# A change to a kernel

A Trainium2 kernel in raw Bass. Each change is traced through the code before it is run; then its result is given, and at the end why.

## The inputs

From the reference program:

~~~python
D_MODEL = 1024
BATCH = 1
SEQ = 256
DEPTH = 2
GRID_W = 64
CTX_LEN = 256
N_EVEN = (DEPTH + 1) // 2
N_ODD = DEPTH // 2
N_MOD = 9
D_FF = 2816
EPS = 1e-6
CONV_DIM = D_MODEL // 2
CONV_WIDTH = 31
CONV_PAD = (CONV_WIDTH - 1) // 2
HEAD_DIM = 64
ATT_HEADS = 8
ATT_KV_HEADS = 2
ATT_GROUP = ATT_HEADS // ATT_KV_HEADS
ATT_DIM = ATT_HEADS * HEAD_DIM
KV_DIM = ATT_KV_HEADS * HEAD_DIM
WINDOW = 128
BLOCK = 128
ROPE_BASE = 10000.0
ROPE_FREQS = HEAD_DIM // 4
Q_OFF = 2 * CONV_DIM
K_OFF = Q_OFF + ATT_DIM
V_OFF = K_OFF + KV_DIM
EVEN_IN = V_OFF + KV_DIM
EVEN_MIX = CONV_DIM + ATT_DIM
ML_HEADS = 4
ML_HEAD_DIM = D_MODEL // ML_HEADS
ML_DIM = ML_HEADS * ML_HEAD_DIM
ML_CHUNK = 128
ODD_IN = 4 * ML_DIM + 4 * ML_HEADS
FORGET_BIAS = 3.0
kernel_name = "hybrid_conv_swa_mlstm_dit_prefix"
_drawn_inputs = setup_inputs
def setup_inputs(seed: int = 0) -> dict:
    key = jax.random.key(seed)
    ks = iter(jax.random.split(key, 32))
    f32 = jnp.float32
    D = D_MODEL
    def nrm(shape, s):
        return jax.random.normal(next(ks), shape, f32) * s
    def gain(shape):
        return 1.0 + nrm(shape, 0.02)
    gate_offset = jnp.tile(jnp.repeat(jnp.array([0.0, FORGET_BIAS], f32), ML_HEADS), 2)
    return {
        "x": nrm((BATCH, SEQ, D), 1.0),
        "c": nrm((BATCH, D), 1.0),
        "ctx": nrm((BATCH, CTX_LEN, D), 1.0),
        "c_ctx": nrm((D,), 1.0),
        "mod_w": nrm((DEPTH, D, N_MOD * D), 0.5 * D ** -0.5),
        "mod_b": nrm((DEPTH, N_MOD * D), 0.02),
        "ffn1_norm": gain((DEPTH, D)),
        "ffn1_w_gu": nrm((DEPTH, D, 2 * D_FF), D ** -0.5),
        "ffn1_w_d": nrm((DEPTH, D_FF, D), D_FF ** -0.5),
        "mix_norm": gain((DEPTH, D)),
        "ffn2_norm": gain((DEPTH, D)),
        "ffn2_w_gu": nrm((DEPTH, D, 2 * D_FF), D ** -0.5),
        "ffn2_w_d": nrm((DEPTH, D_FF, D), D_FF ** -0.5),
        "ev_w_in": nrm((N_EVEN, D, EVEN_IN), D ** -0.5),
        "ev_conv_w": nrm((N_EVEN, CONV_WIDTH, CONV_DIM), CONV_WIDTH ** -0.5),
        "ev_conv_b": nrm((N_EVEN, CONV_DIM), 0.02),
        "ev_conv_ln_g": gain((N_EVEN, CONV_DIM)),
        "ev_conv_ln_b": nrm((N_EVEN, CONV_DIM), 0.02),
        "ev_sink": nrm((N_EVEN, ATT_HEADS), 0.5),
        "ev_w_out": nrm((N_EVEN, EVEN_MIX, D), EVEN_MIX ** -0.5),
        "od_w_in": nrm((N_ODD, D, ODD_IN), D ** -0.5),
        "od_b_gate": gate_offset[None] + nrm((N_ODD, 4 * ML_HEADS), 0.3),
        "od_norm_g": gain((N_ODD, ML_DIM)),
        "od_w_out": nrm((N_ODD, ML_DIM, D), ML_DIM ** -0.5),
        "final_norm": gain((D,)),
    }
def setup_inputs(seed=0):
    import zlib
    import numpy as np
    out = dict(_drawn_inputs(seed))
    spreads = {}
    factors = {'ffn1_norm': 8.0,
     'mix_norm': 6.194,
     'ffn2_norm': 8.0,
     'ev_conv_b': 29.833,
     'ev_conv_ln_g': 52.407,
     'ev_conv_ln_b': 48.128,
     'ev_sink': 8.0,
     'od_norm_g': 64.0,
     'final_norm': 8.192}
    for name, (base, spread) in spreads.items():
        noise = np.random.default_rng([zlib.crc32(name.encode()), seed]).standard_normal(out[name].shape)
        drawn = base * np.exp(spread * noise) if base else spread * noise
        out[name] = __import__('jax').numpy.asarray(drawn.astype(out[name].dtype))
    for name, factor in factors.items():
        out[name] = (out[name] * factor).astype(out[name].dtype)
    return out
~~~

## The kernel

This version passes the check below. Parts that the changes do not touch are left out, as marked.

~~~python
from contextlib import ExitStack
import numpy as np
import concourse.bass as bass
from concourse import mybir
P = 128
D = 1024
KT = D // P
LAT = 256
TOK = 2 * LAT
FF = 2816
FT = FF // P
PARTS = (12, 10)
# ... lines 13 to 16 left out
CT = 4
HD = 64
# ... lines 19 to 21 left out
HM = 4
DH = 256
GRID_W = 64
ROPE_FREQS = 16
NVEC = 9
JOBS = 2 * NVEC
# ... lines 28 to 30 left out
UNIT = 2048
# ... lines 32 to 37 left out
COLS = {}
# ... lines 39 to 52 left out
        for part, n in zip("AB", PARTS):
# ... lines 54 to 65 left out
def build(nc, t, out):
    U, SIZE = schedule()
    NU = len(SIZE)
    with ExitStack() as ctx:
        def sb(name, shape, dt=F32, scope=ctx):
            return scope.enter_context(nc.sbuf_tensor(name, shape, dt))
        def sem(name):
            return ctx.enter_context(nc.semaphore(name))
        xT = sb("xT", [P, KT, TOK])
        hn_hi = sb("hn_hi", [P, KT, TOK], F32R)
        hn_lo = sb("hn_lo", [P, KT, TOK], F32R)
        raw = sb("raw", [P, 2, UNIT])
        w_hi = sb("w_hi", [P, 2, UNIT], F32R)
        w_lo = sb("w_lo", [P, 2, UNIT], F32R)
        gact = sb("gact", [P, 2, TOK])
        prod = sb("prod", [P, 2, TOK])
        t_ring = sb("t_ring", [P, 2, TOK])
        sq = sb("sq", [P, 2, TOK])
        acc = sb("acc", [P, TOK])
        sd = sb("sd", [P, TOK])
        rstd = sb("rstd", [P, TOK])
        inv = sb("inv", [P, 2, 4])
        eps = sb("eps", [P, 1])
# ... lines 89 to 95 left out
        modT = sb("modT", [P, JOBS, KT, 2])
        mat = {n: mats[:, i, :] for i, n in enumerate(MATS)}
        ident, ones = mat["ident"], mat["ones"]
# ... lines 99 to 124 left out
        GATE = {n: gates[:, i] for i, n in enumerate(
            ("li", "f", "abs", "exp", "ln", "lf", "b", "end", "a", "amax", "cmax", "m", "mm", "mq", "arg", "val"))}
        ps = ctx.enter_context(nc.psum_tensor("ps", [P, 8, TOK], F32))
        unit_in = [sem("unit_in0"), sem("unit_in1")]
        hi_made = sem("hi_made")
        lo_made = sem("lo_made")
        unit_mm = sem("unit_mm")
        unit_evac = sem("unit_evac")
        gate_made = sem("gate_made")
        a_hi_made = sem("a_hi_made")
        a_made = sem("a_made")
# ... lines 136 to 141 stand in the diff
        rstd_mm = sem("rstd_mm")
        t_made = sem("t_made")
        hn_hi_made = sem("hn_hi_made")
        hn_made = sem("hn_made")
        c_loaded = sem("c_loaded")
# ... lines 147 to 223 left out
        y_made = sem("y_made")
# ... lines 225 to 230 left out
        W = [TOK] * 5 + [LAT] * 2
# ... lines 232 to 238 left out
        def bank(u, j=0):
# ... lines 240 to 246 left out
        def tokens(s):
            return slice(s * LAT, (s + 1) * LAT)
        def pairs(eng, n, body, first=False):
            lo = 1 if first else 0
            if first:
                body(0, False)
            if n - 1 > lo:
                with eng.Fori(lo, n - 1) as r:
# ... lines 255 to 262 stand in the diff
        for _n in range(10):
            TAP_ORDER += [(2, 2 * _n), (0, 21 + _n), (2, 2 * _n + 1), (1, 21 + _n)]
        TAP_ORDER += [(2, _n) for _n in range(20, CONV_W)]
        TAPS = len(TAP_ORDER)
        TAP_AT = {tap: n for n, tap in enumerate(TAP_ORDER)}
# ... lines 268 to 271 left out
        def diag_place(n):
            q = n % DIAGS
            return (acc, sd, rstd)[q // 4][:, q % 4 * P:(q % 4 + 1) * P]
# ... lines 275 to 315 left out
        def _(sp):
            def load(u0, j, r, src, n):
# ... lines 318 to 320 left out
                else:
                    sp.wait_ge(lo_made, u - 1)
                sp.dma_start(raw[:, (u0 + j) % 2, 0:n], src).then_inc(unit_in[(u0 + j) % 2], 16)
            sp.dma_start(c_in, t["c_in"]).then_inc(c_loaded, 16)
            for i in range(4):
                sp.dma_start(xT[:, 2 * i:2 * i + 2], t["xT"][:, 2 * i:2 * i + 2]).then_inc(x_in[i], 16)
# ... lines 327 to 341 left out
            def ffn(f, name):
                at = 0
# ... lines 344 to 355 left out
            sp.wait_ge(unit_mm, U["ev_in"])
# ... lines 357 to 370 left out
            for k in range(KT):
                sp.wait_ge(y_made, k + 1)
                sp.dma_start(out[:, k, :], t_ring[:, k % 2, 0:LAT]).then_inc(y_out[k % 2], 16)
# ... lines 374 to 376 left out
        def _(pool):
# ... lines 378 to 390 left out
            pool.wait_ge(rstd_mm, 2)
            for n in range(CONV_W):
                if n >= DIAGS:
                    pool.wait_ge(turned_tap, n - DIAGS + 1)
                pool.tensor_scalar(diag_place(n), ident, col("conv_w", n * CT + 3), None, ALU.mult).then_inc(diag_ready, 1)
# ... lines 396 to 399 left out
        def _(pe):
# ... lines 401 to 407 left out
            def begin(u, static=True):
                pe.wait_ge(lo_made, u + 1)
                if not static or u >= 2:
                    pe.wait_ge(unit_evac, u - 1)
            def unit(u0, r, nb, nk, w, operand, at, ready=None):
# ... lines 413 to 419 left out
                last.then_inc(unit_mm, 1)
# ... lines 421 to 429 left out
            def block_columns(b):
                pe.wait_ge(mod_row, b + 1)
                if b >= 2:
                    pe.wait_ge(mod_made, b - 1)
                for m in range(2):
                    last = pe.matmul(ps[:, VECTOR_BANKS[b % 2], 2 * m:2 * m + 2], mrows[:, b % 2, m * P:(m + 1) * P],
                                     sel[:, 8:10], start=True, stop=True)
                last.then_inc(mod_tr, 1)
            def idle_turns(count):
                pe.wait_ge(idle_made, 1)
                for _ in range(count):
                    pe.matmul(ps[:, 7, :], t_ring[:, 0, 0:P], t_ring[:, 0, :], start=True, stop=True)
            def keep_busy(n, count):
                u = LATE_UNIT[n] - 1
                pe.wait_ge(lo_made, u + 1)
# ... lines 445 to 475 stand in the diff
                order += [(j, k) for j in range(2) for k in range(side(w), KT)]
# ... lines 477 to 492 stand in the diff
                    pe.wait_ge(hn_made, k + 1)
                    for b in range(2):
                        o = b * KT * P + k * P
                        last = three(ps[:, bank(u, b), :], weights(u, o, o + P), (hn_hi[:, k, :], hn_lo[:, k, :]),
                                     k == 0, k == KT - 1)
                        if b == 0 and k + 3 < KT:
                            block_products(k + 3)
                    if k + 3 < KT:
                        block_columns(k + 3)
                last.then_inc(unit_mm, 1)
                unit(u + 1, 0, 2, KT, TOK, (hn_hi, hn_lo), lambda b, k: b * KT * P + k * P)
            def ffn(name, f, n, w):
                done = ABASE[name]
                for part, nf in zip("AB", PARTS):
                    up, down = U[f"{name}up{part}"], U[f"{name}down{part}"]
# ... lines 508 to 569 left out
            last.then_inc(unit_mm, 1)
            def score(j, h2):
                tt, s, qt = ATT[j]
                if h2 == 0 and j == 1:
                    pe.wait_ge(unit_evac, E + 6)
# ... lines 575 to 597 left out
            def values(tt, s):
# ... lines 599 to 602 left out
                else:
                    pe.wait_ge(unit_evac, E + 7)
# ... lines 605 to 609 left out
            def conv_turn(n):
                if n == 0:
                    pe.wait_ge(unit_evac, E + 7)
# ... lines 613 to 636 left out
            last.then_inc(unit_mm, 1)
# ... lines 638 to 651 left out
            pe.wait_ge(unit_evac, U["ev_out"])
            for i in range(2):
                u = U["ev_out"] + i
                pe.wait_ge(lo_made, u + 1)
# ... lines 656 to 665 left out
            for i in range(2):
# ... lines 667 to 673 left out
                last.then_inc(unit_mm, 1)
# ... lines 675 to 682 left out
            begin(u)
            BEHIND = 3
            for step in range(KT + BEHIND):
                if step < KT:
                    k = step
                    pe.wait_ge(hn_made, KT * 4 + k + 1)
                    last = three(ps[0:16, bank(u), :], weights(u, k * 16, (k + 1) * 16),
                                 (hn_hi[:, k, :], hn_lo[:, k, :]), k == 0, k == KT - 1)
                    if k == KT - 1:
                        last.then_inc(unit_mm, 1)
# ... lines 693 to 699 stand in the diff
                                     weights(u + 1, k * DH, (k + 1) * DH), k == 0, k == KT - 1)
                    if k == 6:
                        pe.wait_ge(gate_rows, 1)
                        for i in range(4):
                            turned = pe.transpose(ps[:, bank(u), i * 16:(i + 1) * 16],
                                                  gact[0:16, 0, i * P:(i + 1) * P], ident[0:16, 0:16])
                        turned.then_inc(gates_mm, 1)
            last.then_inc(unit_mm, 1)
# ... lines 708 to 721 left out
            def state_up(n, to):
                s, d, h = STATES[n]
                pe.wait_ge(wk_made, n + 1)
                pe.wait_ge(unit_evac, U["od_in"] + 2 * h + 2)
# ... lines 726 to 729 left out
            def turn_keys(h, to):
                pe.wait_ge(unit_evac, U["od_in"] + 2 * h + 1)
# ... lines 732 to 736 left out
            def scores_of(h, to):
                pe.wait_ge(kT_made, h + 1)
                pe.wait_ge(unit_evac, U["od_in"] + 8 + h + 1)
# ... lines 740 to 755 left out
            def slot(n, i):
# ... lines 757 to 767 left out
            def spread_rows(a, b):
                for i in range(a, b):
                    pe.wait_ge(diag_made, i + 1)
                    pe.matmul(ps[:, 4 + i % 2, :], ones, sq[:, i % 2, :], start=True, stop=True).then_inc(diag_mm, 1)
            for n in range(1, 8):
                u = U["od_in"] + n
                begin(u)
                for i in range(4):
# ... lines 776 to 779 left out
                    if i == 3:
                        last.then_inc(unit_mm, 1)
# ... lines 782 to 804 left out
            for n in range(8, 16):
# ... lines 806 to 813 left out
                last.then_inc(unit_mm, 1)
# ... lines 815 to 832 left out
        def _(act):
            linked = [0]
            def link(ins):
                linked[0] += 1
                ins.then_inc(link_s, 1)
                act.wait_ge(link_s, linked[0])
            def head(u0, r, n):
                u = u0 + 2 * r
                act.wait_ge(unit_in[u0 % 2], 16 * (u0 // 2 + 1) + 16 * r)
                if not (isinstance(r, int) and u < 2):
                    act.wait_ge(unit_mm, u - 1)
                act.activation(w_hi[:, u0 % 2, 0:n], raw[:, u0 % 2, 0:n], ACT.Copy).then_inc(hi_made, 1)
# ... lines 845 to 872 stand in the diff
                else:
                    place = sq[:, d0 % 2, 0:w]
                    if not isinstance(r, int) or d0 + 2 * r > 2:
                        act.wait_ge(sq_added, ADDS * n + d0 + 2 * r - 2)
                act.activation(place, xT[:, d0 + 2 * r, 0:w], ACT.Square).then_inc(sq_made, 1)
            def ffn(name, f, n, w):
                tile = 0
                for part, nf in zip("AB", PARTS):
                    up, down = U[f"{name}up{part}"], U[f"{name}down{part}"]
                    a0 = ABASE[name] + tile
                    def pair(r, end):
                        first = isinstance(r, int) and r == 0
                        for j in range(2):
# ... lines 886 to 889 left out
                            act.wait_ge(unit_mm, up + j + 2 * r + 1)
                            act.activation(gact[:, j, 0:w], ps[:, bank(up + j, 0), 0:w], ACT.Silu).then_inc(gate_made, 1)
                            act.wait_ge(unit_evac, up + j + 2 * r + 1)
                            act.activation(a_hi[:, j + 2 * r, 0:w], prod[:, j, 0:w], ACT.Copy).then_inc(a_hi_made, 1)
                        if first and name == "f0" and part == "A":
                            act.wait_ge(c_rows_in, 16)
                            act.activation(c_row, c_row, ACT.Silu).then_inc(c_rows_made, 1)
                    act.preload_act_table(ACT.Silu)
                    pairs(act, nf // 2, pair, name == "f0" and part == "A")
                    tile += nf
                    def down_pair(r, end):
                        first = isinstance(r, int) and r == 0
                        for j in range(2):
                            if not end:
# ... lines 904 to 912 stand in the diff
            for d in range(KT):
                act.wait_ge(x_in[d // 2], 16)
                square_tile(0, d, 0, TOK)
            act.preload_act_table(ACT.Sqrt)
            def block_rows(b):
# ... lines 918 to 920 left out
                act.activation(mrows[:, b % 2, :], ps[:, BLOCK_BANKS[b % 2], 0:LAT], ACT.Copy).then_inc(mod_row, 1)
            norm_sqrt(0)
# ... lines 923 to 937 left out
            for c in range(2):
                head_of(E + c + 2)
                act.wait_ge(unit_mm, E + c + 1)
                act.activation(gact[:, c % 2, :], ps[:, bank(E + c, 1), :], ACT.Sigmoid).then_inc(gate_made, 1)
            for n in range(2):
                head_of(E + 4 + n)
                act.wait_ge(unit_mm, E + 3 + n)
                for b in range(2):
                    act.activation(qk[:, 2 * n + b, :], ps[:, bank(E + 2 + n, b), :], ACT.Copy).then_inc(qk_raw, 1)
            act.wait_ge(unit_mm, E + 5)
            act.activation(qk[:, CT, :], ps[:, bank(E + 4), :], ACT.Copy).then_inc(qk_raw, 1)
            act.activation(gact[:, 0, :], ps[:, bank(E + 4, 1), :], ACT.Copy).then_inc(v_rows, 1)
            head_of(E + 6)
            act.wait_ge(v_mm, 1)
            act.activation(v_att[:].rearrange("p a b -> p (a b)"), ps[:, 5, :], ACT.Copy).then_inc(v_made, 1)
            def gate_of(c):
                act.wait_ge(unit_mm, E + 4 + c)
                act.activation(t_ring[:, c % 2, :], ps[:, bank(E + 3 + c, 1), :], ACT.Sigmoid).then_inc(gate_made, 1)
# ... lines 956 to 958 left out
            def expo(j):
# ... lines 960 to 963 left out
                for h2 in range(2):
                    i = 2 * j + h2
                    src = gact[:, h2, :] if s == 0 else score_place(s)[:, h2, :]
                    act.activation(weight_place(s)[:, h2, :], src, ACT.Exp, bias=att_cols[:, 1, i:i + 1],
                                   scale=HD ** -0.5, accum_out=att_cols[:, 2, i:i + 1])
                for h2 in range(2):
                    i = 2 * j + h2
                    last = act.activation(att_cols[:, 3, i:i + 1], col("sink", tt + 4 * h2), ACT.Exp,
                                          bias=att_cols[:, 1, i:i + 1])
# ... lines 973 to 980 left out
            def turned(j):
# ... lines 982 to 986 left out
                act.activation(turned_place(s)[:, :, :, qt * P:(qt + 1) * P],
                               ps[:, 6:8, 0:n * P].rearrange("p h (k q) -> p h k q", q=P), ACT.Copy).then_inc(pT_made, 1)
            def att_head(g):
                act.wait_ge(pv_mm, g + 1)
                act.activation(hn_hi[:, CT + g // 2, tokens(g % 2)], ps[:, 0, 0:LAT], ACT.Copy).then_inc(att_hi, 1)
# ... lines 992 to 997 left out
            for j in range(2, NJ + 7):
# ... lines 999 to 1006 left out
                if j == NJ + 1:
                    act.wait_ge(turned_tap, CONV_W)
                    act.activation(y[:, 3, :], ps[:, 3, :], ACT.Identity, bias=col("conv_b", 3)).then_inc(conv_made, 1)
                if j >= 6 and (j - 6) % 4 < 2 and j < NJ + 4:
                    att_head(2 * ((j - 6) // 4) + (j - 6) % 4)
            for c in range(CT):
# ... lines 1013 to 1015 left out
                act.activation(sq[:, c % 2, :], y[:, c, :], ACT.Square).then_inc(ln_sq, 1)
            act.wait_ge(ln_mm, 1 + CT)
            act.activation(sd[:], ps[:, 6, :], ACT.Sqrt, bias=eps[:], scale=1.0 / (CT * P)).then_inc(ln_sd, 1)
            for c in range(CT):
# ... lines 1020 to 1032 stand in the diff
            ffn("f2", 2, 3, TOK)
            norm(4)
            act.wait_ge(unit_mm, U["od_gate"] + 1)
            act.activation(gact[0:16, 0, :], ps[0:16, bank(U["od_gate"]), :], ACT.Copy).then_inc(gate_rows, 1)
            head_of(U["od_gate"] + 2)
            act.wait_ge(gates_in, 1)
            link(act.activation(GATE["abs"], GATE["f"], ACT.Abs))
            link(act.activation(GATE["exp"], GATE["abs"], ACT.Exp, scale=-1.0))
            act.activation(GATE["ln"], GATE["exp"], ACT.Ln, bias=1.0).then_inc(ln1p, 1)
            def weighted(n):
# ... lines 1043 to 1045 left out
                act.wait_ge(unit_evac, U["od_in"] + 2 * h + 1)
                act.activation(wk_ring[:, n % 2, :], k_tok[:, STEP_TILE[d][s], h, :], ACT.Copy,
                               scale=GATE["val"][:, d, s, h:h + 1]).then_inc(wk_made, 1)
            def keys_turned(h, at):
                act.wait_ge(kT_mm, h + 1)
                act.activation(kT[:, 2 * h:2 * h + 2, :], ps[:, at, :].rearrange("p (a b) -> p a b", a=2),
                               ACT.Copy).then_inc(kT_made, 1)
# ... lines 1053 to 1058 left out
            def scaled_out(n, at):
# ... lines 1060 to 1063 left out
                act.activation(t_ring[:, n % 2, 0:DH + 1], ps[:, at, 0:DH + 1], ACT.Copy,
                               scale=GATE["lf"][:, d, s, h:h + 1]).then_inc(out_scaled, 1)
                if n >= 2 and OUTS[n - 2][0] == 3:
                    sum_squares(n - 2)
            for n in range(16):
# ... lines 1069 to 1085 left out
                if n >= 12:
                    act.wait_ge(unit_mm, U["od_in"] + n + 1)
# ... lines 1088 to 1091 left out
                for step in steps_of(n + 1):
# ... lines 1093 to 1097 left out
                    elif kind == "out":
                        scaled_out(m, PAIR[step])
                if n == 14:
                    sum_squares(14)
                    sum_squares(15).then_inc(ss_made, 1)
                    act.wait_ge(ss_made, 1)
                    act.activation(ms_cols[:, 1, :], ms_cols[:, 0, :], ACT.Sqrt, bias=eps[:], scale=1.0 / DH)\
                        .then_inc(hsd_made, 1)
            for h in range(HM):
# ... lines 1107 to 1119 stand in the diff
        @block.vector
        def _(dve):
            linked = [0]
            def link(ins):
                linked[0] += 1
                ins.then_inc(link_v, 1)
                dve.wait_ge(link_v, linked[0])
            def rest(u0, r, n):
                dve.wait_ge(hi_made, u0 + 2 * r + 1)
                dve.tensor_tensor(w_lo[:, u0 % 2, 0:n], raw[:, u0 % 2, 0:n], w_hi[:, u0 % 2, 0:n],
                                  ALU.subtract).then_inc(lo_made, 1)
            def rest_of(u):
# ... lines 1132 to 1149 stand in the diff
                if n < 6:
                    dve.wait_ge(mod_made, vector_done(3 * n + 1))
                    for s in range(2):
                        last = dve.scalar_tensor_tensor(out=modT[:, 3 * n + 1, :, s], in0=modT[:, 3 * n + 1, :, s],
                                                        scalar=1.0, in1=col(name, at, KT), op0=ALU.add, op1=ALU.mult)
                    link(last)
# ... lines 1156 to 1182 stand in the diff
                last.then_inc(hn_made, 1)
            def block_vectors(b):
                dve.wait_ge(mod_tr, b + 1)
                bias = cols[:, COLS["mod_b"][0]:COLS["mod_b"][0] + 2 * KT].rearrange("p (m k) -> p k m", m=2)[:, b, :]
                dve.tensor_tensor(modT[:, 0:2, b, :], ps[:, VECTOR_BANKS[b % 2], 0:4].rearrange("p (m s) -> p m s", s=2),
                                  bias.unsqueeze(2).to_broadcast([P, 2, 2]), ALU.add).then_inc(mod_made, 1)
# ... lines 1189 to 1195 stand in the diff
                            dve.wait_ge(y_out[k % 2], 16 * (k // 2))
# ... lines 1197 to 1206 stand in the diff
                    m, k, q = 2 + i // KT, i % KT, i % SLOTS_MOD
                    if i == 0:
                        dve.wait_ge(c_rows_made, 1)
                    dve.wait_ge(mod_made, KT + i)
                    dve.wait_ge(mod_in[q], 16 * (i // SLOTS_MOD + 1))
                    for s in range(2):
                        spent = mod_raw[:, q, :] if s else t_ring[:].rearrange("p a b -> p (a b)")
                        last = dve.tensor_tensor_reduce(out=spent, in0=mod_raw[:, q, :],
                                                        in1=c_row[:, s, :], scale=1.0, scalar=col("mod_b", m * KT + k),
                                                        op0=ALU.mult, op1=ALU.add, accum_out=modT[:, m, k, s:s + 1])
                    last.then_inc(mod_made, 1)
                turned[0] += n
            def ffn(name, f, n, w):
                tile = 0
                vec = 3 * n + 2
                for part, nf in zip("AB", PARTS):
                    up, down = U[f"{name}up{part}"], U[f"{name}down{part}"]
                    g0 = GBASE[name] + tile
                    a0 = ABASE[name] + tile
                    def pair(r, end):
                        for j in range(2):
# ... lines 1228 to 1234 left out
                            dve.tensor_tensor(prod[:, j, 0:w], gact[:, j, 0:w], ps[:, bank(up + j, 1), 0:w],
                                              ALU.mult).then_inc(unit_evac, 1)
                            dve.wait_ge(a_hi_made, a0 + j + 2 * r + 1)
                            dve.tensor_tensor(a_lo[:, j + 2 * r, 0:w], prod[:, j, 0:w], a_hi[:, j + 2 * r, 0:w],
                                              ALU.subtract).then_inc(a_made, 1)
                            if part == "B" or r > 0:
                                vectors(2)
                    for r in range(nf // 2):
                        pair(r, r == nf // 2 - 1)
                    if part == "A":
                        dve.wait_ge(mod_made, vector_done(vec))
                        link(dve.tensor_scalar(modT[:, vec, :, :], modT[:, vec, :, :], 0.5, None, ALU.mult))
# ... lines 1247 to 1254 stand in the diff
                                add_square(n + 1, j, r, w)
                            if end and (part == "A" or j == 0):
                                rest_of(down + j + 2 * r + 2)
                            if part == "A" or not end:
                                vectors(1)
                    for r in range(KT // 2):
                        down_pair(r, r == KT // 2 - 1)
            dve.memset(eps[:], EPS)
            dve.memset(t_ring[:, 0, :], 0.0).then_inc(idle_made, 1)
            for d in range(KT):
                add_square(0, d, 0, TOK)
# ... lines 1266 to 1272 stand in the diff
            block_vectors(1)
            norm_scaled(0, 1)
            block_vectors(2)
            norm_scaled(0, 2)
            for k in range(1, KT):
                norm_rest(0, k)
                if k + 2 < KT:
                    block_vectors(k + 2)
                    norm_scaled(0, k + 2)
            rest_of(1)
# ... lines 1283 to 1290 left out
            def gated_value(c, gate, b):
                u = E + c if c < 2 else E + 3 + c
                dve.wait_ge(gate_made, CONV_G + c + 1)
                dve.tensor_tensor(upad[:, c, :, PAD:PAD + LAT], two_streams(gate), two_streams(ps[:, b, :]),
                                  ALU.mult).then_inc(unit_evac, 1)
            def taps(a, b):
                for n in range(a, b):
                    c, i = TAP_ORDER[n]
                    if i == 0 and c in (0, 2):
                        dve.wait_ge(unit_evac, E + 2 if c == 0 else E + 6)
# ... lines 1301 to 1303 left out
                    else:
                        dve.wait_ge(tap_done, TAP_AT[c, i - 1] + 1)
                        ins = dve.scalar_tensor_tensor(out=dst, in0=src, scalar=col("conv_w", i * CT + c), in1=dst,
# ... lines 1307 to 1311 left out
            def turn_part(i):
# ... lines 1313 to 1315 left out
                dve.tensor_tensor(t_ring[:, i % 2, 0:LAT], ps[:, bank(E + 2 + n, i % 2), 0:LAT], cos_sin[:, 0, :],
                                  ALU.mult).then_inc(*((unit_evac, 1) if i % 2 or i == 4 else (turned_one, 1)))
# ... lines 1318 to 1337 left out
            def largest(j):
# ... lines 1339 to 1352 left out
                dve.scalar_tensor_tensor(out=att_cols[:, 1, 2 * j:2 * j + 2], in0=top, scalar=-HD ** -0.5, in1=sinks,
                                         op0=ALU.mult, op1=ALU.min).then_inc(max_made, 1)
            def denominator(j):
# ... lines 1356 to 1358 left out
                dve.reciprocal(den, den).then_inc(den_made, 1)
# ... lines 1360 to 1366 left out
            for j in range(2, NJ + 8):
# ... lines 1368 to 1371 left out
                if j >= 7 and (j - 7) % 4 < 2 and j < NJ + 5:
                    g = 2 * ((j - 7) // 4) + (j - 7) % 4
                    dve.wait_ge(att_hi, g + 1)
                    dve.tensor_tensor(hn_lo[:, CT + g // 2, tokens(g % 2)], ps[:, 0, 0:LAT],
                                      hn_hi[:, CT + g // 2, tokens(g % 2)], ALU.subtract).then_inc(mix_made, 1)
# ... lines 1377 to 1381 left out
            for c in range(CT):
                dve.tensor_tensor(y[:, c, :], y[:, c, :], sd[:], ALU.subtract).then_inc(ln_cent, 1)
            dve.wait_ge(ln_sd, 1)
            link(dve.reciprocal(rstd[:], sd[:]))
            def ln_scaled(c):
                dve.scalar_tensor_tensor(out=t_ring[:, c % 2, :], in0=y[:, c, :], scalar=col("ln_g", c), in1=rstd[:],
                                         op0=ALU.mult, op1=ALU.mult).then_inc(ln_t, 1)
            ln_scaled(0)
            for c in range(CT):
                if c + 1 < CT:
                    ln_scaled(c + 1)
                dve.wait_ge(ln_hi, c + 1)
                dve.tensor_tensor(hn_lo[:, c, :], gact[:, c % 2, :], hn_hi[:, c, :], ALU.subtract).then_inc(mix_made, 1)
            def mix_out(name, n, w):
# ... lines 1396 to 1404 stand in the diff
                        add_square(n, 2 * i + b, 0, w)
            mix_out("ev_out", 2, TOK)
            norm(2)
            ffn("f1", 1, 2, TOK)
            norm(3)
# ... lines 1410 to 1412 left out
            rest_of(u + 2)
            dve.wait_ge(gates_mm, 1)
            rows = ps[:, bank(u), 0:64].rearrange("p (i d k h) -> p d k i h", i=4, d=2, k=2)
            bias = col("b_gate", 0, 4 * HM).rearrange("p (d k h) -> p d k h", d=2, k=2)
# ... lines 1417 to 1420 left out
            last.then_inc(unit_evac, 1)
            dve.memset(v_tok[:, :, :, DH:DH + 1], 1.0).then_inc(gates_in, 1)
            dve.wait_ge(ln1p, 1)
            dve.scalar_tensor_tensor(out=GATE["lf"], in0=GATE["f"], scalar=0.0, in1=GATE["ln"], op0=ALU.min,
                                     op1=ALU.subtract).then_inc(lf_made, 1)
            def flat(ap):
                return ap.rearrange("p d s h -> p (d s h)")
            def spread(i, values):
                if i >= 2:
                    dve.wait_ge(diag_mm, i - 1)
                dve.tensor_tensor(sq[:, i % 2, :].rearrange("p (h n) -> p h n", h=HM),
                                  ident.unsqueeze(1).to_broadcast([P, HM, P]),
                                  values.unsqueeze(2).to_broadcast([P, HM, P]), ALU.mult).then_inc(diag_made, 1)
# ... lines 1434 to 1444 left out
            def hidden(i):
# ... lines 1446 to 1450 left out
                dve.tensor_tensor(four(t_ring[:, i % 2, :]), four(ps[:, 4 + i % 2, :]),
                                  hide.unsqueeze(1).to_broadcast([P, HM, P]), ALU.subtract).then_inc(hid_made, 1)
            def chain():
# ... lines 1454 to 1462 left out
                dve.tensor_tensor(g["ln"][:, :, 2:4, :], g["m"][:, :, 2:4, :], g["mq"][:, :, 2:4, :],
                                  ALU.subtract).then_inc(arg_made, 1)
# ... lines 1465 to 1487 left out
            def head_output(n, at):
# ... lines 1489 to 1501 left out
                if s == 2:
                    dve.tensor_scalar(dst, total[:, 0:DH], den, None, ALU.mult).then_inc(h_made, 1)
# ... lines 1504 to 1506 left out
            for n in range(16):
                u = U["od_in"] + n
                rest_of(u + 2)
                dve.wait_ge(unit_mm, u + 1)
# ... lines 1511 to 1531 left out
                last.then_inc(unit_evac, 1)
                if n == 0:
                    dve.wait_ge(cum_mm, 1)
                    dve.tensor_copy(flat(GATE["b"]), ps[:, 7, 0:32])
                    dve.tensor_copy(flat(GATE["end"]), ps[:, 7, 32:64])
                    dve.tensor_tensor(flat(GATE["a"]), flat(GATE["li"]), ps[:, 7, 0:32], ALU.subtract).then_inc(a_cols, 1)
# ... lines 1538 to 1554 left out
                if n == 14:
                    dve.wait_ge(hsd_made, 1)
                    link(dve.reciprocal(ms_cols[:, 1, :], ms_cols[:, 1, :]))
                    for h in range(HM):
                        for i in (h, HM + h):
                            dve.tensor_scalar(xT[:, i, LAT:TOK], xT[:, i, LAT:TOK], ms_cols[:, 1, i:i + 1], None,
                                              ALU.mult).then_inc(hnorm, 1)
# ... lines 1562 to 1569 left out
            def gated(h):
# ... lines 1571 to 1573 left out
                dve.tensor_tensor(two_streams(prod[:, h % 2, :]), two_streams(ps[:, 6 + h % 2, :]),
                                  oT[:, 2 * h:2 * h + 2, :], ALU.mult).then_inc(hz_made, 1)
# ... lines 1576 to 1591 left out
def shape_constants():
# ... lines 1593 to 1610 left out
    inv = np.float32(10000.0) ** (-np.arange(ROPE_FREQS, dtype=np.float32) / np.float32(ROPE_FREQS))
# ... lines 1612 to 1624 left out
def layout(x, c, ctx, c_ctx, mod_w, mod_b, ffn1_norm, ffn1_w_gu, ffn1_w_d, mix_norm, ffn2_norm, ffn2_w_gu,
# ... lines 1626 to 1649 left out
    half = CT * P
# ... lines 1651 to 1683 left out
~~~

## The check

Each version is built for the chip and then run in the instruction-level simulator with its race detector on. The run must end, and the outputs must be finite and agree with the reference within bounds. A version can fail by a data race, a semaphore race, a deadlock, NaN or inf, wrong values, a read of memory that it has not written, or a refusal by the build. The simulator fills memory that was never written with NaN and refuses most reads of bytes that still belong to an earlier tile. The race detector takes semaphore waits and drains, with what follows from them, as order. Queue order serves between TensorE's matmuls and transposes, except in the row-tile case below; on another engine it does not order a compute instruction's write after an earlier compute instruction's read, whatever the distance. It also counts as data races, when nothing orders them, two engines on one PSUM bank and 32-partition quadrant, reads included; two matmuls from different row tiles of one tiling mode into one bank and quadrant; and two Pool instructions in which different Q7 cores both read or both write the same 16 partitions, the cores being counted from each operand's start partition. A wait on an engine's compute instruction covers its earlier compute instructions. Most reads of SBUF or PSUM bytes last written under another tensor's name are refused, padding included.

## Change 1, to the kernel above

~~~diff
--- before.py
+++ after.py
@@ -136,6 +136,11 @@
         x_in = [sem(f"x_in{i}") for i in range(4)]
         sq_made = sem("sq_made")
         sq_added = sem("sq_added")
+        res_part = sem("res_part")
+        sq_half = sem("sq_half")
+        late_hi = sem("late_hi")
+        late_lo = sem("late_lo")
+        rstd_half = sem("rstd_half")
         norm_mm = sem("norm_mm")
         sd_made = sem("sd_made")
         rstd_made = sem("rstd_made")
@@ -255,8 +260,23 @@
                     body(r, False)
             body(n - 1, True)
         LATE_UNIT = {1: U["ev_in"] + 1, 2: U["f1upA"] + 1, 3: U["f2upA"] + 1, 4: U["od_in"], 5: U["f3upA"] + 1, 6: NU}
-        ADDS = KT - 2
-        BUSY = {n: (6, 7, 11) for n in range(1, 6)}
+        ADDS = KT - 3
+        BUSY = {n: 4 for n in range(1, 6)}
+        TILE6_DONE = {2: 2, 5: 6}
+        LATENT7_DONE = {1: 1, 2: 3, 3: 4, 4: 5}
+        STREAM_AT = [KT * sum(w // LAT for w in W[:n]) for n in range(len(W))]
+        def stream_done(n, k, s):
+            return STREAM_AT[n] + k * (W[n] // LAT) + s + 1
+        QUARTER = UNIT // 4
+        LATE_QUARTERS = {n: (0, 1, 2, 3) if n == 4 else (0, 2, 1, 3) for n in range(1, 6)}
+        SPLIT_SPREAD = (1, 2, 3)
+        def spread_place(n, s):
+            return ps[:, 6 if s == 1 and n in SPLIT_SPREAD else 7, s * LAT:(s + 1) * LAT]
+        def late_done(n, i):
+            return 3 * (n - 1) + i + 1
+        def late_place(n, i):
+            q = LATE_QUARTERS[n][i]
+            return LATE_UNIT[n] % 2, slice(q * QUARTER, (q + 1) * QUARTER)
         STEP_TILE = ((2, 3, 0, 1), (3, 2, 1, 0))
         EARLY = 30
         TAP_ORDER = [(n % 2, n // 2) for n in range(EARLY + 12)]
@@ -445,31 +465,47 @@
                 pe.wait_ge(unit_evac, u - 1)
                 for _ in range(count):
                     pe.matmul(ps[:, bank(u, 1), :], w_hi[:, u % 2, 0:P], w_hi[:, u % 2, 0:TOK], start=True, stop=True)
+            def token_sums(n, squares, i, start, stop):
+                return pe.matmul(ps[:, 6, i * P:(i + 1) * P], squares[:, i * P:(i + 1) * P], ones, start=start, stop=stop,
+                                 skip_group_check=True)
             def norm_sums(n):
+                blocks = range(W[n] // P)
+                half = len(blocks) // 2 if n in LATENT7_DONE else 0
                 pe.wait_ge(sq_added, ADDS * (n + 1))
+                for i in blocks:
+                    token_sums(n, acc, i, i == 0, False)
+                pe.wait_ge(sq_made, KT * n + KT - 1)
+                for i in blocks:
+                    token_sums(n, sq[:, 0, :], i, False, False)
+                if half:
+                    pe.wait_ge(sq_half, n)
+                    for i in range(half):
+                        token_sums(n, sq[:, 1, :], i, False, True)
                 pe.wait_ge(sq_made, KT * (n + 1))
-                for i in range(W[n] // P):
-                    pe.matmul(ps[:, 6, i:i + 1], acc[:, i * P:(i + 1) * P], ones[:, 0:1], start=True, stop=False)
-                    last = pe.matmul(ps[:, 6, i:i + 1], sq[:, 1, i * P:(i + 1) * P], ones[:, 0:1], start=False, stop=True)
+                for i in blocks[half:]:
+                    last = token_sums(n, sq[:, 1, :], i, False, True)
                 last.then_inc(norm_mm, 1)
             def norm_spread(n):
                 pe.wait_ge(rstd_made, n + 1)
-                pe.matmul(ps[:, 7, 0:W[n]], ones, rstd[:, 0:W[n]], start=True, stop=True).then_inc(rstd_mm, 1)
+                blocks = W[n] // P
+                for i in range(blocks):
+                    at = i * P % LAT
+                    last = pe.matmul(spread_place(n, i * P // LAT)[:, at:at + P], inv[:, 1, i:i + 1].to_broadcast([P, P]),
+                                     ident, start=True, stop=True)
+                    if n in SPLIT_SPREAD and 2 * (i + 1) == blocks:
+                        last.then_inc(rstd_half, 1)
+                last.then_inc(rstd_mm, 1)
             def norm(n):
-                if n in BUSY:
-                    keep_busy(n, BUSY[n][0])
                 norm_sums(n)
-                if n in BUSY:
-                    keep_busy(n, BUSY[n][1])
                 norm_spread(n)
                 if n in BUSY:
-                    keep_busy(n, BUSY[n][2])
+                    keep_busy(n, BUSY[n])
             def hn_ready(n):
                 def ready(k):
                     pe.wait_ge(hn_made, KT * n + k + 1)
                 return ready
             def side(w):
-                return 5 if w == TOK else 2
+                return 4 if w == TOK else 2
             def first_units(u0, n, w):
                 ready = hn_ready(n)
                 order = [(j, k) for k in range(side(w)) for j in range(2)]
@@ -477,16 +513,19 @@
                 for j, k in order:
                     if j == 0:
                         ready(k)
-                    if k == 0:
-                        begin(u0 + j)
+                    if (j, k) == (0, 0):
+                        begin(u0)
+                    if (j, k) == (1, 0):
+                        pe.wait_ge(late_lo, late_done(n, 1))
+                        pe.wait_ge(unit_evac, u0)
+                    if (j, k) == (1, KT // 2):
+                        pe.wait_ge(lo_made, u0 + 2)
                     for b in range(2):
                         o = b * KT * P + k * P
                         last = three(ps[:, bank(u0 + j, b), 0:w], weights(u0 + j, o, o + P),
                                      (hn_hi[:, k, 0:w], hn_lo[:, k, 0:w]), k == 0, k == KT - 1)
                     if k == KT - 1:
                         last.then_inc(unit_mm, 1)
-                    if n == 0 and j == 0 and k + 1 < KT:
-                        block_columns(k + 1)
             def start_units(u):
                 begin(u)
                 for k in range(KT):
@@ -693,7 +732,10 @@
                 if step >= BEHIND:
                     k = step - BEHIND
                     if k == 0:
-                        begin(u + 1)
+                        pe.wait_ge(late_lo, late_done(4, 1))
+                        pe.wait_ge(unit_evac, u)
+                    if k == KT // 2:
+                        pe.wait_ge(lo_made, u + 2)
                     for i in range(4):
                         last = three(ps[:, KEY_BANKS[i], 0:DH],
                                      (hn_hi[:, k, i * P:(i + 1) * P], hn_lo[:, k, i * P:(i + 1) * P]),
@@ -845,28 +887,51 @@
             def head_of(u):
                 if u < NU:
                     head(u, 0, SIZE[u])
-            def norm_root(n):
-                act.preload_act_table(ACT.Sqrt)
-                norm_sqrt(n)
+            def late_head(n, i):
+                slot, part = late_place(n, i)
+                if i == 0:
+                    u = LATE_UNIT[n]
+                    act.wait_ge(unit_in[slot], 16 * (u // 2 + 1))
+                    act.wait_ge(unit_mm, u - 1)
+                act.activation(w_hi[:, slot, part], raw[:, slot, part], ACT.Copy)\
+                    .then_inc(late_hi if i < 3 else hi_made, 1)
             def norm_sqrt(n):
                 w = W[n]
                 act.wait_ge(norm_mm, n + 1)
-                act.activation(inv[:, 0, 0:w // P], ps[:, 6, 0:w // P], ACT.Sqrt, bias=eps[:], scale=1.0 / D)\
+                sums = ps[:, 6, 0:w].rearrange("p (i c) -> p i c", c=P)[:, :, 0:1]
+                act.activation(inv[:, 0, 0:w // P].unsqueeze(2), sums, ACT.Sqrt, bias=eps[:], scale=1.0 / D)\
                     .then_inc(sd_made, 1)
             def norm_head(n, k):
-                act.wait_ge(t_made, KT * n + k + 1)
                 for s in streams(W[n]):
-                    last = act.activation(hn_hi[:, k, tokens(s)], t_ring[:, k % 2, tokens(s)], ACT.Identity,
-                                          bias=modT[:, 3 * n, k, s:s + 1])
-                last.then_inc(hn_hi_made, 1)
+                    act.wait_ge(t_made, stream_done(n, k, s))
+                    act.activation(hn_hi[:, k, tokens(s)], t_ring[:, k % 2, tokens(s)], ACT.Identity,
+                                   bias=modT[:, 3 * n, k, s:s + 1]).then_inc(hn_hi_made, 1)
             def norm_heads(n):
                 for k in range(KT):
                     norm_head(n, k)
             def norm(n):
-                norm_root(n)
-                head_of(LATE_UNIT[n])
                 if n < 6:
+                    late_head(n, 1)
+                norm_sqrt(n)
+                if n < 6:
+                    late_head(n, 2)
+                    late_head(n, 3)
                     norm_heads(n)
+            def end_squares(n, tile6_waits):
+                w = W[n]
+                if n < 6:
+                    late_head(n, 0)
+                if tile6_waits:
+                    act.wait_ge(res_part, TILE6_DONE[n])
+                    square_tile(n, KT - 2, 0, w)
+                if n in LATENT7_DONE:
+                    act.wait_ge(res_part, LATENT7_DONE[n])
+                    act.activation(sq[:, 1, tokens(0)], xT[:, KT - 1, tokens(0)], ACT.Square).then_inc(sq_half, 1)
+                    act.wait_ge(unit_evac, LATE_UNIT[n] - 1)
+                    act.activation(sq[:, 1, tokens(1)], xT[:, KT - 1, tokens(1)], ACT.Square).then_inc(sq_made, 1)
+                else:
+                    act.wait_ge(unit_evac, LATE_UNIT[n] - 1 if n < 6 else NU)
+                    square_tile(n, KT - 1, 0, w)
             def square_tile(n, d0, r, w):
                 if isinstance(r, int) and d0 + 2 * r == 0:
                     place = acc[:, 0:w]
@@ -904,9 +969,13 @@
                                 head(down + j + 2, r, nf * P)
                             elif part == "A" or j == 0:
                                 head_of(down + j + 2 * r + 2)
-                            if part == "B":
+                            if part == "B" and end and j == 1:
+                                end_squares(n + 1, False)
+                            elif part == "B":
                                 act.wait_ge(unit_evac, down + j + 2 * r + 1)
                                 square_tile(n + 1, j, r, w)
+                    if part == "B":
+                        act.preload_act_table(ACT.Sqrt)
                     pairs(act, KT // 2, down_pair, part == "B")
             act.wait_ge(c_loaded, 16)
             act.activation(c_act[:].rearrange("p k c -> p (k c)"), c_in, ACT.Silu).then_inc(c_made, 1)
@@ -1020,13 +1089,14 @@
                 act.wait_ge(ln_t, c + 1)
                 link(act.activation(gact[:, c % 2, :], t_ring[:, c % 2, :], ACT.Silu, bias=col("ln_b", c)))
                 act.activation(hn_hi[:, c, :], gact[:, c % 2, :], ACT.Copy).then_inc(ln_hi, 1)
-            for i in range(4):
+            act.preload_act_table(ACT.Sqrt)
+            for i in range(3):
                 u = U["ev_out"] + i
-                if i < 3:
-                    head_of(u + 2)
+                head_of(u + 2)
                 act.wait_ge(unit_evac, u + 1)
                 for b in range(2):
                     square_tile(2, 2 * i + b, 0, TOK)
+            end_squares(2, True)
             norm(2)
             ffn("f1", 1, 2, TOK)
             norm(3)
@@ -1107,13 +1177,14 @@
                 act.wait_ge(hz_made, h + 1)
                 act.activation(hn_hi[:, 2 * h:2 * h + 2, 0:LAT], prod[:, h % 2, :].rearrange("p (a b) -> p a b", a=2),
                                ACT.Copy).then_inc(hz_hi, 1)
-            for i in range(4):
+            act.preload_act_table(ACT.Sqrt)
+            for i in range(3):
                 u = U["od_out"] + i
-                if i < 3:
-                    head_of(u + 2)
+                head_of(u + 2)
                 act.wait_ge(unit_evac, u + 1)
                 for b in range(2):
                     square_tile(5, 2 * i + b, 0, LAT)
+            end_squares(5, True)
             norm(5)
             ffn("f3", 3, 5, LAT)
             norm(6)
@@ -1132,18 +1203,20 @@
                 if u < NU:
                     rest(u, 0, SIZE[u])
             def add_square(n, d0, r, w):
-                if isinstance(r, int) and d0 + 2 * r in (0, KT - 1):
+                if isinstance(r, int) and d0 + 2 * r in (0, KT - 2, KT - 1):
                     return
                 dve.wait_ge(sq_made, KT * n + d0 + 2 * r + 1)
                 if not isinstance(r, int) or d0 + 2 * r > 1:
                     dve.wait_ge(sq_added, ADDS * n + d0 + 2 * r - 1)
                 dve.tensor_tensor(acc[:, 0:w], acc[:, 0:w], sq[:, d0 % 2, 0:w], ALU.add).then_inc(sq_added, 1)
-            def residual(u0, b, r, d0, vec, w):
+            def residual(u0, b, r, d0, vec, w, tells=False):
                 for s in streams(w):
                     last = dve.scalar_tensor_tensor(
                         out=xT[:, d0 + 2 * r, tokens(s)], in0=ps[:, bank(u0, b), tokens(s)],
                         scalar=modT[:, vec, d0 + 2 * r, s:s + 1], in1=xT[:, d0 + 2 * r, tokens(s)],
                         op0=ALU.mult, op1=ALU.add)
+                    if w == TOK and s == 0 and isinstance(r, int) and d0 + 2 * r == KT - 1 and tells:
+                        last.then_inc(res_part, 1)
                 return last
             def norm_gain(n):
                 name, at = GAIN[n]
@@ -1156,27 +1229,37 @@
             def norm_rstd(n):
                 w = W[n]
                 dve.wait_ge(sd_made, n + 1)
-                link(dve.reciprocal(inv[:, 1, 0:w // P], inv[:, 0, 0:w // P]))
-                dve.tensor_tensor(rstd[:, 0:w].rearrange("p (i n) -> p i n", n=P),
-                                  ident.unsqueeze(1).to_broadcast([P, w // P, P]),
-                                  inv[:, 1, 0:w // P].unsqueeze(2).to_broadcast([P, w // P, P]),
-                                  ALU.mult).then_inc(rstd_made, 1)
+                dve.reciprocal(inv[:, 1, 0:w // P], inv[:, 0, 0:w // P]).then_inc(rstd_made, 1)
+            def late_rest(n, i):
+                slot, part = late_place(n, i)
+                if i < 3:
+                    dve.wait_ge(late_hi, late_done(n, i))
+                else:
+                    dve.wait_ge(hi_made, LATE_UNIT[n] + 1)
+                dve.tensor_tensor(w_lo[:, slot, part], raw[:, slot, part], w_hi[:, slot, part], ALU.subtract)\
+                    .then_inc(late_lo if i < 3 else lo_made, 1)
             def norm(n):
-                norm_gain(n)
+                if n < 6:
+                    late_rest(n, 0)
                 norm_rstd(n)
-                rest_of(LATE_UNIT[n])
+                if n < 6:
+                    late_rest(n, 1)
                 norm_apply(n)
             def norm_scaled(n, k):
                 if k >= 2 and n < 6:
                     dve.wait_ge(hn_made, KT * n + k - 1)
                 for s in streams(W[n]):
+                    if k == 0 and s == 0 and n in SPLIT_SPREAD:
+                        dve.wait_ge(rstd_half, n)
+                    elif k == 0:
+                        dve.wait_ge(rstd_mm, n + 1)
                     gain = modT[:, 3 * n + 1, k, s:s + 1] if n < 6 else col(GAIN[n][0], k)
                     last = dve.scalar_tensor_tensor(out=t_ring[:, k % 2, tokens(s)], in0=xT[:, k, tokens(s)],
-                                                    scalar=gain, in1=ps[:, 7, tokens(s)], op0=ALU.mult, op1=ALU.mult)
-                last.then_inc(t_made if n < 6 else y_made, 1)
+                                                    scalar=gain, in1=spread_place(n, s), op0=ALU.mult, op1=ALU.mult)
+                    last.then_inc(t_made if n < 6 else y_made, 1)
             def norm_rest(n, k):
-                dve.wait_ge(hn_hi_made, KT * n + k + 1)
                 for s in streams(W[n]):
+                    dve.wait_ge(hn_hi_made, stream_done(n, k, s))
                     last = dve.scalar_tensor_tensor(out=hn_lo[:, k, tokens(s)], in0=t_ring[:, k % 2, tokens(s)],
                                                     scalar=modT[:, 3 * n, k, s:s + 1], in1=hn_hi[:, k, tokens(s)],
                                                     op0=ALU.add, op1=ALU.subtract)
@@ -1189,7 +1272,6 @@
                 dve.wait_ge(mod_made, b + 1)
                 link(dve.tensor_scalar(modT[:, 1, b, :], modT[:, 1, b, :], 1.0, col("ffn1", b), ALU.add, ALU.mult))
             def norm_apply(n):
-                dve.wait_ge(rstd_mm, n + 1)
                 if n == 6:
                     for k in range(KT):
                         if k >= 2:
@@ -1197,10 +1279,14 @@
                         norm_scaled(n, k)
                     return
                 norm_scaled(n, 0)
-                for k in range(KT):
+                norm_rest(n, 0)
+                norm_scaled(n, 1)
+                for k in range(1, KT):
                     if k + 1 < KT:
                         norm_scaled(n, k + 1)
                     norm_rest(n, k)
+                    if k in (3, 5):
+                        late_rest(n, 2 + (k == 5))
             turned = [0]
             def vectors(n):
                 for i in range(turned[0], min(turned[0] + n, NMOD)):
@@ -1247,8 +1333,10 @@
                     tile += nf
                     def down_pair(r, end):
                         for j in range(2):
+                            if end and part == "B" and j == 1:
+                                norm_gain(n + 1)
                             dve.wait_ge(unit_mm, down + j + 2 * r + 1)
-                            residual(down + j, 0, r, j, vec, w).then_inc(unit_evac, 1)
+                            residual(down + j, 0, r, j, vec, w, part == "B").then_inc(unit_evac, 1)
                             if not end:
                                 rest(down + j + 2, r, nf * P)
                             if part == "B":
@@ -1266,7 +1354,6 @@
             dve.wait_ge(par_in, 48)
             norm_rstd(0)
             block_vectors(0)
-            dve.wait_ge(rstd_mm, 1)
             norm_scaled(0, 0)
             rest_of(0)
             norm_rest(0, 0)
@@ -1396,9 +1483,13 @@
                 dve.wait_ge(mod_made, vector_done(3 * n - 1))
                 for i in range(4):
                     u = U[name] + i
+                    if i == 3:
+                        norm_gain(n)
                     dve.wait_ge(unit_mm, u + 1)
-                    residual(u, 0, 0, 2 * i, 3 * n - 1, w)
-                    residual(u, 1, 0, 2 * i + 1, 3 * n - 1, w).then_inc(unit_evac, 1)
+                    last = residual(u, 0, 0, 2 * i, 3 * n - 1, w)
+                    if i == 3:
+                        last.then_inc(res_part, 1)
+                    residual(u, 1, 0, 2 * i + 1, 3 * n - 1, w, True).then_inc(unit_evac, 1)
                     if i < 3:
                         rest_of(u + 2)
                     for b in range(2):
~~~

### Trace

1. Hunks in order.
 - Five new semaphores: res_part, sq_half, late_hi, late_lo, rstd_half.
 - ADDS goes from 6 to 5, BUSY becomes 4, and tables and place helpers are added.
 - PE: token sums take 128 columns per block in bank 6. The spread multiplies broadcast inv by ident into bank 7, or bank 6 for s=1 of norms 1-3. first_units gets split waits, and block_columns is dropped there.
 - PE gate loop: begin(u+1) is split.
 - ACT: late_head by quarters, strided norm_sqrt, norm_head per stream, end_squares. The Sqrt preload moves earlier.
 - DVE: add_square skips tile 6, residual signals res_part, rstd is no longer built, late_rest is added, norm_scaled waits for itself, and norm_gain moves earlier.

2. Square bookkeeping. DVE adds tiles 1..5, which is five increments, so `ADDS = KT - 3` fits. Tile d waits for `ADDS * n + d - 2`. Tile 6 (slot 0) therefore needs add 4, and tile 7 (slot 1) needs add 5. For norm 2 that is 14 and 15, with PE waiting for 15. PE reads acc, then sq slot 0 at `sq_made` 8n+7 (tile 6 is the seventh square), then slot 1 at 8n+8, but at norms 1 to 4 its first half already at `sq_half` n. The sum has all eight tiles.

3. Does the early half of tile 7 overwrite tile 5's square before DVE has added it? end_squares has no sq_added wait on that branch. It does wait for res_part, which the residual of tile 7, s=0, increments. In DVE order add_square of tile 5 stands before that residual, both in down_pair (r=2, j=1 before r=3) and in mix_out (i=2 before i=3). A wait on an engine's compute instruction covers its earlier compute instructions, so the slot is free. The xT half just written is also covered, and the other half is disjoint.

4. Values of res_part. f0 B tile 7 gives 1. ev_out tile 6 gives 2 and tile 7 s=0 gives 3. f1 gives 4, f2 gives 5, od_out tile 6 gives 6. In od_out w is LAT, so `w == TOK` suppresses a second increment. The tables {2:2, 5:6} and {1:1, 2:3, 3:4, 4:5} agree. Part A passes tells False. DVE's r is a Python integer, so the isinstance test holds. sq_half reaches n at norms 1..4.

5. PSUM bits in bank 6. Only the first matmul has start=True; it clears the bits of the whole bank. Blocks 1..3 with start=False overwrite, then all accumulate, as the Trainium skill's PSUM page describes for groups on disjoint columns. No later start falls inside the set. norm_sqrt reads column 0 of each block, [P,4,1] into [P,4,1]. Every column of ones gives the same sum. Shapes agree, also for w=256 with two blocks.

6. The spread. out[m, j] is the sum over k of inv[k]·ident[k, j], which is inv[j] on every partition: the wanted row. Blocks 0 and 1 land at 0 and 128 of s=0, and blocks 2 and 3 at 256 and 384. The stationary operand has step 0 along the free dimension, with partitions from dim 0; both operands are SBUF fp32. inv[:, 1] is written by the reciprocal that increments rstd_made before PE reads it.

7. Does DVE read a bank that PE still writes? For norms 1-3 rstd_half follows block 1, the last write of bank 7; blocks 2 and 3 go to bank 6, and DVE waits for rstd_mm before s=1. For norms 0, 4, 5, 6 everything is in bank 7 behind rstd_mm n+1. rstd_half counts 1, 2, 3 for those n. ACT's read of bank 6 precedes PE's rewrite through sd_made and rstd_made.

8. PE now sums into bank 6 while residuals of tiles 6 and 7 read bank(u, b), and later DVE reads bank 6 while first_units writes. The body of bank() is left out. The register loops use bank(up + j) for u0+2r, so the bank must repeat every two units, at two banks a unit. That suggests four banks, but which four is not printed. The visible code uses 5, 6 and 7 directly beside bank(), as in v_att's bank 5 and the sums in bank 6. Some doubt stays on the unseen lines.

9. Quarters. An up unit lays b=0 at 0..1023 and b=1 at 1024..2047. Tiles k<4 need quarters 0 and 2, the first two in (0, 2, 1, 3). PE takes (1,0) after late_lo 3(n-1)+2 and (1,4) after `lo_made, u0 + 2`. For n=4 k·256 with k<4 lies in quarters 0 and 1, matching (0,1,2,3). With side 4 and with side 2, (1,4) comes before every later k of j=1.

10. Counts for the late unit. late_hi and late_lo rise three per norm; hi_made and lo_made rise once, at i=3. Order per engine: unit LATE-1 is headed by head_of at j=0 (or i=2 in the mixes) before late_head 0. DVE likewise calls rest_of first. The wait `unit_mm, u - 1` frees both weight slots of unit u-2, and late_rest inherits it through late_hi. SP reloads raw only after lo_made of that unit, which covers all four DVE quarters and, through hi_made, ACT's reads.

11. Cycle? late_head 0 precedes the tile 7 square and waits for its load and for unit_mm of u-2. The load waits for lo_made u-1, which needs only unit u-2's lo. `sp.wait_ge(unit_mm, U["ev_in"])` needs only f0's matmuls, whose weights were made before. PE reaches norm_sums without any late quarter. The SP lines left out cannot be checked. DVE's late_rest 0 and 1 need ACT's late_head 0 and 1, both before norm_sqrt; late_rest 2 and 3 come at k=3 and 5, with ACT's parts issued before norm_heads. No cycle appears.

12. Stream counts. STREAM_AT is 0, 16, 32, 48, 64, 80, 88. Norm 1, k=0, s=1 waits for 18, and t_made was incremented 16+2 times. Norm 5 with one stream: k=7 waits for 88. hn_hi_made follows the same rule. hn_made stays one per k. Norm 6 makes y_made once per k, as SP's `y_made, k + 1` expects.

13. Ring reuse. scaled(2) waits for hn_made 8n+1, so rest(0) has read slot 0, and ACT's read came before it. The new order scaled 0, rest 0, scaled 1, scaled 2, rest 1 keeps this. The removed rstd_mm waits sit in norm_scaled at k=0, norm 0 included.

14. norm_gain ahead of the last residual waits on mod_made, which DVE itself raises. Norm 1 needs vector 4, the 24th of this set; f0 calls have made 20+8+20+6=54 by then. The last trip of part B calls no vectors after the new place, so no production was moved behind the wait. The block_columns removal touches only n == 0, which start_units serves with k+3.

15. Preloads. ACT between the earlier Sqrt preload and norm_sqrt runs Copy and Square, the cheap kind of function. norm 0 keeps its own preload.

16. Weighing. No fault was found in counts, slots or order. The riskiest new access is the early write of sq[:, 1, tokens(0)], closed by `act.wait_ge(res_part, LATENT7_DONE[n])`. Next is bank 6 as second spread place, closed by rstd_mm for its write and resting on the unseen bank() for first_units. The expectation is a pass, with a data race on bank 6 as the main residue.

Verdict before the run: it passes the check (chance of passing: 84 in 100).

### Result

The version passed the check. It also gave the right result on a Trainium2 chip.

## Why change 1 passed

A near version failed with a data race:

~~~text
PsumBankConflict: PSUM bank conflict (core 0): DVE READ(ps) and the earlier PE WRITE(ps) both use PSUM bank 7, partitions 0-31, and nothing orders them: the earlier instruction is PE instruction #1704 and engine DVE is only synchronized with PE instructions through #1702.
Prior Instruction I-2233 :  PE Matmult out=[dt.float32@ps_set+3968:[[4096, 128], [1, 128]]] in=[dt.float32@mats_set:[[896, 128], [1, 128]], dt.float32@inv_set+7:[[8, 128], [0, 128]]] start_tensor_calc=True stop_tensor_calc=True tile_size=(128, 128) tile_position=(0, 0)  update:S[rstd_mm]++1
[cut]
~~~

From that version to this one:

~~~diff
--- before.py
+++ after.py
@@ -270,4 +270,7 @@
         QUARTER = UNIT // 4
         LATE_QUARTERS = {n: (0, 1, 2, 3) if n == 4 else (0, 2, 1, 3) for n in range(1, 6)}
+        SPLIT_SPREAD = (1, 2, 3)
+        def spread_place(n, s):
+            return ps[:, 6 if s == 1 and n in SPLIT_SPREAD else 7, s * LAT:(s + 1) * LAT]
         def late_done(n, i):
             return 3 * (n - 1) + i + 1
@@ -487,7 +490,8 @@
                 blocks = W[n] // P
                 for i in range(blocks):
-                    last = pe.matmul(ps[:, 7, i * P:(i + 1) * P], inv[:, 1, i:i + 1].to_broadcast([P, P]), ident,
-                                     start=True, stop=True)
-                    if 2 * (i + 1) == blocks:
+                    at = i * P % LAT
+                    last = pe.matmul(spread_place(n, i * P // LAT)[:, at:at + P], inv[:, 1, i:i + 1].to_broadcast([P, P]),
+                                     ident, start=True, stop=True)
+                    if n in SPLIT_SPREAD and 2 * (i + 1) == blocks:
                         last.then_inc(rstd_half, 1)
                 last.then_inc(rstd_mm, 1)
@@ -1246,11 +1250,11 @@
                     dve.wait_ge(hn_made, KT * n + k - 1)
                 for s in streams(W[n]):
-                    if k == 0 and s == 0 and W[n] == TOK:
-                        dve.wait_ge(rstd_half, n + 1)
+                    if k == 0 and s == 0 and n in SPLIT_SPREAD:
+                        dve.wait_ge(rstd_half, n)
                     elif k == 0:
                         dve.wait_ge(rstd_mm, n + 1)
                     gain = modT[:, 3 * n + 1, k, s:s + 1] if n < 6 else col(GAIN[n][0], k)
                     last = dve.scalar_tensor_tensor(out=t_ring[:, k % 2, tokens(s)], in0=xT[:, k, tokens(s)],
-                                                    scalar=gain, in1=ps[:, 7, tokens(s)], op0=ALU.mult, op1=ALU.mult)
+                                                    scalar=gain, in1=spread_place(n, s), op0=ALU.mult, op1=ALU.mult)
                     last.then_inc(t_made if n < 6 else y_made, 1)
             def norm_rest(n, k):
~~~

The easiest break is DVE reading the spread while PE still writes it. For norms 1 to 3, DVE starts stream 0 at `rstd_half`, which PE raises on block 1, while blocks 2 and 3 may still be running.

The near version put all four blocks in `ps[:, 7, ...]`. Its message names the PE write at `ps_set+3968`, which is 7·512+384, block 3 of bank 7, reading `inv_set+7` (inv[:, 1, 3]). DVE was synchronized only through #1702. That is likely block 1, two matmuls before #1704, so `rstd_half` covered neither later block. The columns differ, but the bank and quadrant are the same. The message does not tell which norm it was.

Here `spread_place` sends stream 1 of norms 1 to 3 to bank 6, and `norm_scaled` waits for `rstd_mm` before reading it. Norms 0, 4, 5 and 6 stay in bank 7 behind the full `rstd_mm`. Bank 6 held the token sums, but ACT's read of them precedes the new write through `sd_made` and `rstd_made`.

The rule, two engines on one PSUM bank and quadrant with nothing ordering them, is in the check and in the message. The Trainium skill's PSUM page also calls it a hardware error, reads included. The chip run of this version gave the right result; the near version on a chip is not run.

The trace in hindsight. The forecast was right. Step 7 decided it: it found `rstd_half` on block 1, the last write of bank 7 for norms 1 to 3, and blocks 2 and 3 in bank 6. Recounted and correct: 14 and 15 in step 2, `res_part` values 1 to 6, `STREAM_AT` 0 to 88, 54 vectors in step 14.



Step 8 rested on the left-out body of `bank()` and guessed four banks. The pass settles that the simulator found no conflict on bank 6, not the layout itself. Step 11 could not see some SP lines; the run ended, so no deadlock arose there. Step 14 rested on the unseen `vector_done` and counted norm 1 only.

To carry over. When a PSUM result is released to a reader before its last matmul, check that the remaining matmuls write another bank or quadrant, or are ordered against the reader, since disjoint columns of one bank and quadrant still conflict. Check too that the new bank's last reader is finished before it is overwritten.
